# A change to a kernel

A Trainium2 kernel in raw Bass. Each change is traced through the code before it is run; then its result is given, and at the end why.

## The inputs

From the reference program:

~~~python
D_MODEL = 1024
BATCH = 1
SEQ = 256
DEPTH = 2
N_CONV_LAYERS = DEPTH // 2
N_ATTN_LAYERS = DEPTH - N_CONV_LAYERS
N_HEADS = 8
HEAD_DIM = D_MODEL // (2 * N_HEADS)
V_HEAD_DIM = 2 * HEAD_DIM
CONV_WIDTH = 31
FFN_CONV_WIDTH = 3
D_FF = ((8 * D_MODEL // 3 + 255) // 256) * 256
N_BUCKETS = 32
MAX_DISTANCE = 128
MAX_EXACT = N_BUCKETS // 2
Q_BLOCK = 128
EPS = 1e-6
N_MIXERS = 2
CHUNK = 64
RMS_EPS = 1e-6
RWKV_HEAD = 64
RWKV_HEADS = D_MODEL // RWKV_HEAD
DECAY_LORA = max(32, int(round(1.8 * D_MODEL ** 0.5 / 32)) * 32)
A_LORA = max(32, int(round(1.8 * D_MODEL ** 0.5 / 32)) * 32)
GATE_LORA = max(32, int(round(0.6 * D_MODEL ** 0.8 / 32)) * 32)
GN_EPS = 64e-5
N_SHIFT_MIX = 6
SGU_BLOCK = 128
D_SGU = D_MODEL
SGU_GROUPS = 8
SGU_GROUP_DIM = D_SGU // SGU_GROUPS
LN_EPS = 1e-5
D_FF_2 = -(-8 * D_MODEL // (3 * 256)) * 256
N_A = (DEPTH + 1) // N_MIXERS + (0 if N_MIXERS == 2 else 0)
N_B = DEPTH // N_MIXERS
_drawn_inputs = setup_inputs
def setup_inputs(seed=0):
    out = dict(first_inputs(seed))
    for name, value in second_inputs(seed + 1).items():
        if name != "x":
            out[name + "_2"] = value
    return out
def setup_inputs(seed=0):
    import zlib
    import numpy as np
    out = dict(_drawn_inputs(seed))
    spreads = {}
    factors = {'cm_b1': 2.966, 'rwkv_gn_b_2': 3.584, 'sgu_b_in_2': 4.847, 'sgu_ln_b_2': 8.0}
    for name, (base, spread) in spreads.items():
        noise = np.random.default_rng([zlib.crc32(name.encode()), seed]).standard_normal(out[name].shape)
        drawn = base * np.exp(spread * noise) if base else spread * noise
        out[name] = __import__('jax').numpy.asarray(drawn.astype(out[name].dtype))
    for name, factor in factors.items():
        out[name] = (out[name] * factor).astype(out[name].dtype)
    return out
~~~

## The kernel

This version passes the check below. Parts that the changes do not touch are left out, as marked.

~~~python
from contextlib import ExitStack
import math
import numpy as np
import concourse.bass as bass
from concourse import mybir
F32 = mybir.dt.float32
F32R = mybir.dt.float32r
ALU = mybir.AluOpType
ACT = mybir.ActivationFunctionType
AX_X = mybir.AxisListType.X
ds = bass.ds
P = 128
D = 1024
T = 256
# ... lines 15 to 18 left out
PE_TAPS = 16
# ... lines 20 to 57 left out
RIDES, LOADS_BEFORE = {}, {}
# ... lines 59 to 66 left out
def riders(name, i, r):
    if name not in RIDES:
        return []
    first, per, slots = RIDES[name]
    found = [(per * i + (first + j), j % slots, per // slots * i + (LOADS_BEFORE[name][j % slots] + j // slots + 1))
# ... lines 72 to 92 left out
CONSTS = [("ident", P), ("ones", P), ("eps", 3), ("heads", P), ("before", P), ("upto", P)] + [(f"level{n}", P) for n in range(7)] \
# ... lines 94 to 99 left out
NCONST = _at
EARLY = CCOL["heads"]
def constants():
# ... lines 103 to 107 left out
    put("ones", np.ones((P, P)))
# ... lines 109 to 119 left out
    put("whole_row", (np.arange(15)[None, :] == 7) * np.ones((P, 1)))
    put("future", np.repeat((np.arange(384)[None, :] < 127) * -1e30, 8, axis=0))
    return out
def program(nc, w8, w11, wmod, par, con, xin, relb, crow, lora_in, lora_out, sgu_ws, sgu_bs, out):
    scratch = nc.dram_tensor("rel_bias_rows", (HEADS, 384), F32, kind="Internal").ap()
    with ExitStack() as ctx:
        used = {}
        def S(name):
            if name not in used:
                used[name] = ctx.enter_context(nc.semaphore(name))
            return used[name]
# ... lines 131 to 145 left out
        con_sb = fixed("con_sb", [P, NCONST])
# ... lines 147 to 232 left out
        PS = [ctx.enter_context(nc.psum_tensor(f"ps{n}", [P, 512], F32)) for n in range(8)]
# ... lines 234 to 238 left out
        def const(name, width=P):
            return con_sb[:, CCOL[name]:CCOL[name] + width]
        eps, ln_eps, gn_eps = (con_sb[:, CCOL["eps"] + n:CCOL["eps"] + n + 1] for n in range(3))
        ident, ones, heads_ones = const("ident"), const("ones"), const("heads")
# ... lines 243 to 273 left out
        def wait(eng, sem, value):
            if isinstance(value, int) and value <= 0:
                return
            eng.wait_ge(sem, value)
# ... lines 278 to 297 left out
            eng.wait_ge(S("x_added_vector" if mine else "x_added_gpsimd"), len(of) * n + of.index(c) + 1)
        class Chain:
            def __init__(self, eng, sem):
                self.eng, self.sem, self.n = eng, sem, 0
            def add(self, ins):
                ins.then_inc(self.sem, 1)
                self.n += 1
            def sync(self, but=0):
                self.eng.wait_ge(self.sem, self.n - but)
            def link(self, ins):
                self.add(ins)
                self.sync()
        @block.sync
        def _(sp):
            sp.dma_start(cond[:], crow.to_broadcast([P, D])).then_inc(S("c_landed"), 16)
            def load_mod(m, s, slots):
                wait(sp, mod_done, slot_free(m, s) if isinstance(m, int) else m - (slots - 1))
                sp.dma_start(modraw[:, s], wmod[ds(m, 1)].rearrange("a p n -> p (a n)")).then_inc(mod_landed[s], 16)
            def load_unit(name, i, r):
                kt = TILES[name]
                src = w8 if kt == KT else w11
                wait(sp, lo_made, START[name] - 3 + r + 4 * i)
                sp.dma_start(raw[:, r, 0:kt * P], src[ds(OWN[name] + 4 * i + r, 1)].rearrange("a p n -> p (a n)")
                             ).then_inc(raw_landed[r], 16)
            def load_riders(name, i, r):
                for m, s, _ in riders(name, i, r):
                    load_mod(m, s, RIDES[name][2])
            def distance_biases():
                sp.wait_ge(S("bias_rows"), 1)
                sp.dma_start(scratch, xt[0:HEADS].rearrange("p a t -> p (a t)")[:, 0:384]).then_inc(S("rows_stored"), 16)
                sp.wait_ge(S("rows_stored"), 16)
                sp.wait_ge(mod_done, 96)
                skewed = bass.AP(tensor=scratch.tensor, offset=0, ap=[[1, P], [384, HEADS], [1, T]])
                sp.dma_start(biasrev[:], skewed).then_inc(S("bias_landed"), 16)
            def lora_weights():
                sp.wait_ge(evac_done, START["rw_r"])
                sp.dma_start(l1[:], lora_in.rearrange("p (c n) -> p c n", c=DC)).then_inc(S("lora_landed"), 16)
                sp.dma_start(l2[:], lora_out.rearrange("p (c n) -> p c n", c=3)).then_inc(S("lora_landed"), 16)
            def gating_weights():
                sp.wait_ge(evac_done, START["sgu_v"])
                sp.dma_start(wsr[:], sgu_ws.rearrange("p (g j) -> p g j", g=DC)).then_inc(S("sgu_landed"), 16)
                sp.dma_start(bsb[:].rearrange("p g i -> p (g i)"), sgu_bs.to_broadcast([P, D])
                             ).then_inc(S("sgu_landed"), 16)
            after_four = {"att_q": distance_biases, "rw_r": lora_weights,
                          "sgu_v": gating_weights}
            sp.dma_start(X[:], xin.rearrange("p (c t) -> p c t", c=DC)).then_inc(x_landed, 16)
            for m in range(MOD_START):
                load_mod(m, m % SLOTS, SLOTS)
                if m == 0:
                    sp.dma_start(con_sb[:, 0:EARLY], con[:, 0:EARLY]).then_inc(con_landed, 16)
                if m == 1:
                    sp.dma_start(par_sb[:], par).then_inc(par_landed, 16)
            for r in range(LEAD):
                load_unit("conv_up", 0, r)
            def body(name, i):
                for r in range(SLOTS):
                    if r >= LEAD or name != "conv_up" or not isinstance(i, int):
                        load_unit(name, i, r)
                    if r == SLOTS - 1:
                        rides = name, i, 0
                    elif isinstance(i, int) and i == 0:
                        before = NAMES[max(NAMES.index(name) - 1, 0)]
                        rides = before, COUNT[before] // SLOTS - 1, r + 1
                    else:
                        rides = name, i - 1, r + 1
                    if rides[0] != name or r == SLOTS - 1 or not isinstance(i, int) or i:
                        load_riders(*rides)
            for name in NAMES:
                if name == "conv_down":
                    sp.dma_start(con_sb[:, EARLY:NCONST], con[:, EARLY:NCONST]).then_inc(S("rest_landed"), 16)
                    sp.dma_start(small[0:32, 16:24], relb).then_inc(S("rest_landed"), 16)
                if name in after_four:
                    body(name, 0)
                    after_four[name]()
                    body(name, 1)
                else:
                    bodies(sp, name, lambda i, last: body(name, i), peel_first=True)
            for c in range(DC):
                wait_x(sp, 7, c)
                sp.dma_start(out[:, c * T:(c + 1) * T], X[:, c]).then_inc(S("stored"), 16)
            sp.wait_ge(S("stored"), 16 * DC)
        @block.tensor
        def _(pe):
            def keep_busy(n, bank, width=T):
                for _ in range(n):
                    pe.matmul(PS[bank][:, 0:width], ones, con_sb[:, 0:width], start=True, stop=True)
            def early_taps(c, q):
                pe.wait_ge(S("diags_made"), c + 1)
                pe.wait_ge(evac_done, 2 * c + 2)
                wait(pe, S("cv_ready"), c - 1)
                for j in range(PE_TAPS):
                    ins = pe.matmul(PS[5 + 2 * q][:, 0:T], diags[:, q, j],
                                    upad[:].rearrange("p c t -> p (c t)")[:, ds((PAD + T) * c + j, T)],
                                    start=(j == 0), stop=(j == PE_TAPS - 1))
                ins.then_inc(S("taps_done"), 1)
            def between_conv_units(i, r):
                if r % 2 == 0 and not (isinstance(i, int) and 2 * i + r // 2 == 0):
                    early_taps(2 * i + (r // 2 - 1), (r // 2 + 1) % 2)
            def layer(name, oh, ol, between=None, peel_first=False, fresh=False, beside=0):
                kt, start = TILES[name], START[name]
                down = kt == KT_DOWN
                def body(i, last):
                    for r in range(SLOTS):
                        u = start + 4 * i + r
                        k0 = kt * (r % 2) if down else 0
                        bank = PS[r - r % 2 if down else r]
                        pe.wait_ge(lo_made, u + 1)
                        if not (fresh and isinstance(i, int) and i == 0):
                            wait(pe, evac_done, u - 3)
                        elif r == 0:
                            pe.wait_ge(evac_done, start)
                        for k in range(kt):
                            if r == 0 or (down and r == 1):
                                pe.wait_ge(S("hidden_split") if down else operand_ready, ready_at[name] + k0 + k + 1)
                            w = slice(k * P, (k + 1) * P)
                            first = k == 0 and (not down or r % 2 == 0)
                            final = k == kt - 1 and (not down or r % 2 == 1)
                            pe.matmul(bank[:, 0:T], lo[:, r, w], oh[:, k0 + k], start=first, stop=False)
                            pe.matmul(bank[:, 0:T], hi[:, r, w], ol[:, k0 + k], start=False, stop=False)
                            ins = pe.matmul(bank[:, 0:T], hi[:, r, w], oh[:, k0 + k], start=False, stop=final)
                            if beside and isinstance(i, int) and i == 0 and r == 0 and k < kt - 1:
                                keep_busy(1, 7, beside)
                        ins.then_inc(mm_done, 1)
                        if between:
                            between(i, r)
                bodies(pe, name, body, peel_first=(start == 0) or peel_first)
            def sum_chunks(ready, base, src, columns, done):
                for c in range(DC):
                    if base and c:
                        keep_busy(1, 7)
                    pe.wait_ge(ready, base + c + 1)
                    ins = pe.matmul(STAT[:, columns:columns + T], ones, src[:, c], start=(c == 0), stop=(c == DC - 1))
                ins.then_inc(done, 1)
            def norm(n):
                sum_chunks(S("xsq_ready"), DC * n, SQ, T, S("xstat_done"))
            def first_layer(name, n):
                def between(i, r):
                    if isinstance(i, int) and i == 0 and r == 1:
                        pe.wait_ge(S("sq_added"), squares_added(n, True) + DC - 2)
                        pe.matmul(STAT[:, T:2 * T], ones, Y[:, 0], start=True, stop=False)
                        pe.wait_ge(S("xsq_ready"), DC * (n + 1))
                        pe.matmul(STAT[:, T:2 * T], ones, Y[:, DC - 1], start=False, stop=True
                                  ).then_inc(S("xstat_done"), 1)
                layer(name, OH, OL, between, peel_first=True, fresh=True, beside=T)
            def out_layer(name, oh, ol, n, then):
                layer(name, oh, ol)
                pe.wait_ge(S("sq_added"), squares_added(n, False) + DC - 2)
                pe.matmul(STAT[:, 0:T], ones, SQ[:, 0], start=True, stop=False)
                pe.wait_ge(S("ysq_ready"), DC * (n + 1))
                pe.matmul(STAT[:, 0:T], ones, SQ[:, DC - 1], start=False, stop=True).then_inc(S("ystat_done"), 1)
                keep_busy(then, 7)
            pe.wait_ge(con_landed, 16)
            norm(0)
            pe.wait_ge(mod_done, 11)
            keep_busy(14, 7)
            layer("conv_up", OH, OL, between_conv_units)
            keep_busy(5, 6)
            early_taps(DC - 1, 1)
            for c in range(DC):
                pe.wait_ge(S("cv_ready"), c + 1)
                ins = pe.matmul(STAT[:, 0:T], ones, cv[:, c], start=(c == 0), stop=(c == DC - 1))
            ins.then_inc(S("cv_sum"), 1)
            keep_busy(2, 0)
            for c in range(DC):
                pe.wait_ge(S("cvsq_ready"), c + 1)
                ins = pe.matmul(PS[6][:, 0:T], ones, SQ[:, c], start=(c == 0), stop=(c == DC - 1))
            ins.then_inc(S("cv_var"), 1)
            keep_busy(9, 0)
            out_layer("conv_down", OH, OL, 0, 0)
            pe.wait_ge(S("rest_landed"), 32)
            pe.matmul(PS[6][0:HEADS, 0:384], small[0:32, 16:24], con_sb[0:32, CCOL["bucket"]:CCOL["bucket"] + 384],
                      start=True, stop=True).then_inc(S("rows_done"), 1)
            keep_busy(15, 7)
            norm(1)
            keep_busy(8, 7)
            layer("ffn0_up", OH, OL, peel_first=True, beside=P)
            out_layer("ffn0_down", GH, GL, 1, 19)
            first_layer("att_v", 2)
            layer("att_k", OH, OL)
            def transposes(count, src, banks, copied, done):
                for g in range(count):
                    wait(pe, copied, g - len(banks) + 1)
                    for q in range(4):
                        ins = pe.transpose(PS[banks[g % len(banks)]][:, q * P:(q + 1) * P], src(g, q), ident)
                    ins.then_inc(done, 1)
            pe.wait_ge(evac_done, START["att_k"])
            transposes(4, lambda g, q: V[:, 4 * (g % 2) + q, (g // 2) * P:(g // 2 + 1) * P], (4, 5, 6, 7),
                       S("vt_copied"), S("vt_done"))
            layer("att_q", PH, PL)
            pe.wait_ge(evac_done, START["att_out"])
            pe.wait_ge(S("vt_copied"), 4)
            pe.matmul(PS[5][:, 0:2], ones, small[:, 2:4], start=True, stop=True).then_inc(S("lam_sum"), 1)
            NA = 2 * HEADS
            def scores(n):
                h, qb = n // 2, n % 2
                nk = P * (qb + 1)
                wait(pe, S("att_scaled"), n - 1)
                for c in range(2):
                    rows = slice(HEAD_DIM * c, HEAD_DIM * (c + 1))
                    ins = pe.matmul(PS[2 * (n % 2) + c][:, 0:nk], Q[rows, h, qb * P:(qb + 1) * P], K[rows, h, 0:nk],
                                    start=True, stop=True)
                ins.then_inc(S("att_scores"), 1)
            scores(0)
            for n in range(NA + 2):
                if n + 1 < NA:
# ... lines 503 to 519 stand in the diff
                    ins.then_inc(S("pv_done"), 1)
            for c in range(HEADS):
                pe.wait_ge(S("osq_ready"), c + 1)
                w = CCOL["whole_row"] + 7 - c
                ins = pe.matmul(PS[0][0:HEADS, 0:T], con_sb[:, w:w + HEADS], SQ[:, c], start=(c == 0), stop=(c == HEADS - 1))
            ins.then_inc(S("ostat_done"), 1)
            keep_busy(4, 7)
            pe.wait_ge(S("oinv_ready"), 1)
            for c in range(HEADS):
                wait(pe, S("o_normed"), c - 2)
                pe.matmul(PS[1 + c % 3][:, 0:T], ident[0:HEADS, c:c + 1].to_broadcast([HEADS, P]), inv[0:HEADS, 0],
                          start=True, stop=True).then_inc(S("o_spread"), 1)
            out_layer("att_out", OH, OL, 2, 8)
            norm(3)
            keep_busy(8, 7)
            layer("ffn1_up", OH, OL, peel_first=True, beside=P)
            out_layer("ffn1_down", GH, GL, 3, 8)
            norm(4)
            keep_busy(18, 7)
            layer("rw_r", OH, OL, peel_first=True, beside=P)
            pe.wait_ge(S("lora_landed"), 32)
            pe.wait_ge(evac_done, START["rw_k"])
            for j, (c0, width, bank, p0) in enumerate([(0, LORA, 0, 0), (LORA, LORA, 1, LORA), (2 * LORA, P, 2, 0),
                                                       (2 * LORA + P, P, 3, 0)]):
                src = min(j, 2)
                for k in range(DC):
                    pe.wait_ge(S("xs_ready"), 3 * k + src + 1)
                    ins = pe.matmul(PS[bank][p0:p0 + width, 0:T], l1[:, k, c0:c0 + width], xs[src][:, k],
                                    start=(k == 0), stop=(k == DC - 1))
                ins.then_inc(S("lora1_done"), 1)
            for j in range(3 * DC):
                c, b = divmod(j, 3)
                bank = PS[4 + j % 4]
                pe.wait_ge(S("lora1_used"), [1, 2, 4][b])
                wait(pe, S("lora2_used"), j - 3)
                if b == 0:
                    ins = pe.matmul(bank[:, 0:T], l2[0:LORA, 0, c * P:(c + 1) * P], root[0:LORA, 0], start=True, stop=True)
                elif b == 1:
                    ins = pe.matmul(bank[:, 0:T], l2[LORA:P, 0, c * P:(c + 1) * P], root[LORA:P, 0], start=True, stop=True)
                else:
                    pe.matmul(bank[:, 0:T], l2[:, 1, c * P:(c + 1) * P], root[:, 1], start=True, stop=False)
                    ins = pe.matmul(bank[:, 0:T], l2[:, 2, c * P:(c + 1) * P], inv[:, 0], start=False, stop=True)
                ins.then_inc(S("lora2_done"), 1)
            layer("rw_k", RH2, RL2)
            pe_groups = [slice(2 * g, 2 * g + 2) for g in range(4)]
            def half_sums(dst, src, c):
                w = CCOL["half_row"] + 14 - 2 * c
                return pe.matmul(dst, con_sb[:, w:w + RH], src, start=(c == 0), stop=(c == DC - 1))
            def spread_halves(dst, head_rows, rows, c):
                return pe.matmul(dst, head_rows[:, c * P:(c + 1) * P], rows, start=True, stop=True)
            def kk_squares(i, r):
                k = 4 * i + r
                if 1 <= k < 5:
                    pe.wait_ge(S("lora2_used"), 3 * DC)
                    pe.wait_ge(S("kksq_ready"), k)
                    for c in (2 * k - 2, 2 * k - 1):
                        ins = half_sums(PS[4][0:RH, 0:T], BON[:, c], c)
                    if k == 4:
                        ins.then_inc(S("kkstat_done"), 1)
                if 6 <= k:
                    pe.wait_ge(S("kkinv_ready"), 1)
                    pe.wait_ge(S("head_rows_made"), 1)
                    for c in range(4 * (k - 6), 4 * (k - 6) + 4):
                        wait(pe, S("kk_ready"), c - 2)
                        spread_halves(PS[5 + c % 3][:, 0:T], head_rows_k, inv[0:RH, 0], c).then_inc(S("kk_spread"), 1)
            layer("rw_v", OH, OL, kk_squares, peel_first=True)
            pe.wait_ge(evac_done, START["rw_out"])
            def rw_src(g, q):
                if g < 4:
                    return V_[:, 4 * (g % 2) + q, (g // 2) * P:(g // 2 + 1) * P]
                return (Bt_ if g < 6 else Kt_)[:, 4 * (g % 2) + q, 0:P]
            def turn(g):
                wait(pe, S("rwt_copied"), g - 3)
                for q in range(4):
                    ins = pe.transpose(PS[g % 4][:, q * P:(q + 1) * P], rw_src(g, q), ident)
                ins.then_inc(S("rwt_done"), 1)
            for g in range(4):
                turn(g)
            keep_busy(16, 4)
            pe.wait_ge(S("kk_ready"), DC)
# ... lines 600 to 607 left out
            def start_inverse(tb):
                for b in range(4):
                    n = 4 * tb + b
                    rows = slice(RN * (b % 2), RN * (b % 2 + 1))
                    if b < 2:
                        wait(pe, S("x_copied"), 24 * tb)
                    wait(pe, S("at_made"), n - 1)
# ... lines 615 to 619 left out
                for b in range(4):
                    n = 4 * tb + b
                    if b < 2:
                        wait(pe, S("t_added"), 24 * tb)
                    wait(pe, S("t0_copied"), n - 1)
                    keep_busy(1 if b else 3, 2 + b % 2)
# ... lines 626 to 629 left out
            def x_part(tb, step):
# ... lines 631 to 636 left out
                wait(pe, S("x_copied"), n - 1)
# ... lines 638 to 640 left out
            def tx_part(tb, step):
                n, b, w = 24 * tb + step, step % 4, 2 << (step // 4)
                pe.wait_ge(S("x_copied"), n + 1)
                wait(pe, S("t_added"), n - 1)
# ... lines 645 to 738 left out
            keep_busy(5, 7)
            pe.wait_ge(S("gninv_ready"), 1)
            pe.wait_ge(S("head_rows_made"), 2)
            for c in range(DC):
                wait(pe, S("gn_scaled"), c - 2)
# ... lines 744 to 750 left out
            def gate_sums(i, r):
                if 4 * i + r == 0:
                    pe.wait_ge(evac_done, START["sgu_u"])
                    for c in range(DC):
                        ins = pe.matmul(STAT[:, 0:T], ones, Vs_[:, c], start=(c == 0), stop=(c == DC - 1))
                    ins.then_inc(S("sv_sum"), 1)
                if 4 * i + r == 3:
                    pe.wait_ge(S("ws_copied"), 2)
                    for c in range(DC):
                        pe.wait_ge(S("svsq_ready"), c + 1)
                        ins = pe.matmul(PS[6][:, 0:T], ones, SQ[:, c], start=(c == 0), stop=(c == DC - 1))
                    ins.then_inc(S("sv_var"), 1)
            layer("sgu_u", OH, OL, gate_sums, peel_first=True)
            keep_busy(8, 0)
# ... lines 765 to 767 left out
            keep_busy(4, 0)
            pe.wait_ge(S("vnt_copied"), 4)
            pe.wait_ge(S("wsT_ready"), 1)
            for g in range(DC):
                wait(pe, S("sgu_used"), g - 1)
# ... lines 773 to 779 left out
        def _(act):
            def weights_hi(name, i, r, kt):
# ... lines 782 to 784 left out
                wait(act, mm_done, u - 3)
# ... lines 786 to 855 left out
            def conv_ffn_up(name, l):
                def evacuate(i, r, u):
# ... lines 858 to 862 left out
                    wait(act, S("prod_made"), pair - 1)
# ... lines 864 to 886 left out
            def diagonals(c, q):
                wait(act, S("taps_done"), c - 1)
# ... lines 889 to 897 left out
            def conv_up(i, r, u):
                if r % 2:
                    act.wait_ge(mm_done, u + 1)
                    c = 2 * i + r // 2
                    wait(act, evac_done, START["conv_up"] + 4 * i + r - 3)
# ... lines 903 to 941 left out
            for n in range(NA + 2):
                if n < NA:
                    nk, s = P * (n % 2 + 1), n % 2
                    act.wait_ge(S("att_negmax"), n + 1)
                    wait(act, S("att_probs"), n - 1)
# ... lines 947 to 950 left out
                if 1 <= n <= NA:
# ... lines 952 to 954 left out
                    wait(act, S("pv_done"), m - 1)
                    act.activation(aT[:, m % 2, 0:nk], PS[4 + m % 2][:, 0:nk], ACT.Copy).then_inc(S("aT_copied"), 1)
                if n >= 2:
                    m = n - 2
                    act.wait_ge(S("pv_done"), m + 1)
                    act.activation(O[:, m // 2, (m % 2) * P:(m % 2 + 1) * P], PS[6 + m % 2][:, 0:P], ACT.Copy
                                   ).then_inc(S("o_copied"), 1)
                    if m % 2:
                        act.wait_ge(S("o_copied"), m + 1)
# ... lines 964 to 1042 left out
            def x_copy(tb, step):
                n, b = 24 * tb + step, step % 4
                act.wait_ge(S("x_done"), n + 1)
                wait(act, S("tx_done"), n - 1)
                act.activation(flat(Xs[:, b % 2]), PS[b % 2][:, :], ACT.Copy).then_inc(S("x_copied"), 1)
            def z_copy(tb, b):
                n = 4 * tb + b
                act.wait_ge(S("z_done"), n + 1)
                wait(act, S("u_done"), n - 1)
                act.activation(Zs[:, b % 2], PS[bank_set(tb, b) + 3][:, 0:256], ACT.Copy).then_inc(S("z_copied"), 1)
            def u_copy(tb, b):
                n = 4 * tb + b
                act.wait_ge(S("u_done"), n + 1)
                wait(act, S("yc_done"), n - 1)
                wait(act, S("state_done"), min(n - 1, 4))
# ... lines 1058 to 1089 left out
            def gelu_out(dst, first, k):
                act.wait_ge(S("gelu_input"), first + k + 1)
# ... lines 1092 to 1129 left out
        def _(dve):
# ... lines 1131 to 1206 left out
            def modulation(first, count, done):
                dve.wait_ge(mod_done, done)
                chain.link(dve.tensor_tensor(mods[:, first:first + count], mod_sums[:, first:first + count],
                                             cols("mod_b", first, count), ALU.add))
# ... lines 1211 to 1246 left out
            def conv_up(i, r, u):
# ... lines 1248 to 1257 left out
                first = PE_TAPS
                chain.add(dve.tensor_scalar(sums[0], upad[:, c, first:first + T], col("cm_dw", first * DC + c),
                                            col("cm_dwb", c), ALU.mult, ALU.add))
                chain.add(dve.tensor_scalar(sums[1], upad[:, c, first + 1:first + 1 + T],
                                            col("cm_dw", (first + 1) * DC + c), None, ALU.mult))
                for j in range(first + 2, TAPS):
                    to = sums[(j - first) % 2]
# ... lines 1265 to 1291 left out
            dve.tensor_tensor(xt[0:HEADS].rearrange("p a t -> p (a t)")[:, 0:384], PS[6][0:HEADS, 0:384],
                              con_sb[0:HEADS, CCOL["future"]:CCOL["future"] + 384], ALU.add).then_inc(S("bias_rows"), 1)
            pair0 = {n: FC * k for k, n in enumerate(UP)}
            def product(q, pair, a, b):
                dve.wait_ge(S("silu_made"), pair + 1)
                wait(dve, S("hidden_split"), pair - 1)
# ... lines 1298 to 1376 left out
            for n in range(NA + 1):
                if n < NA:
                    h, qb, s = n // 2, n % 2, n % 2
                    nk = P * (qb + 1)
                    wait(dve, S("att_exp"), 2 * n - 2)
# ... lines 1382 to 1389 left out
                if n >= 1:
# ... lines 1391 to 1394 left out
                    wait(dve, S("aT_done"), m - 1)
# ... lines 1396 to 1439 left out
            for j in range(2 * DC):
                chain.add(dve.tensor_tensor_scan(cum[:, j, 1:P + 1], ones, W_[:, j // 2, (j % 2) * P:(j % 2 + 1) * P], 0.0,
# ... lines 1442 to 1492 left out
            def start_inverse(tb):
                for b in range(4):
                    dve.wait_ge(S("at_done"), 4 * tb + b + 1)
                    wait(dve, S("ml_made"), (20 + b + 1) * tb)
# ... lines 1497 to 1509 left out
            both = con_sb[:, CCOL["before"]:CCOL["before"] + 2 * P].unsqueeze(1).to_broadcast([P, 2, 2 * P])
            def gram_masks(tb, b):
                n, p = 4 * tb + b, bank_set(tb, b)
                dve.wait_ge(S("gram_done"), n + 1)
                wait(dve, S("yc_done"), n - 1)
# ... lines 1515 to 1519 left out
            def state_out(tb, b):
# ... lines 1521 to 1524 left out
                first = 8 * (b // 2) + b % 2
                dve.tensor_tensor(SZ[rows, first:first + 7:2],
# ... lines 1527 to 1620 left out
        def _(pool):
            def add_squares(x, ready, n, of_x):
                for c in range(1, DC - 1):
                    pool.wait_ge(ready, DC * n + c + 1)
                    wait(pool, S("sq_added"), squares_added(n, of_x) + c - 1)
# ... lines 1626 to 1685 left out
            for tb in range(2):
# ... lines 1687 to 1689 left out
                for step in range(24):
                    n, b = 24 * tb + step, step % 4
                    wait(pool, S("x_done"), n - 1)
# ... lines 1693 to 1711 left out
def kernel(**inputs):
# ... lines 1713 to 1745 left out
    first = np.concatenate([a["rwkv_w1_2"][0], a["rwkv_a1_2"][0], np.pad(a["rwkv_g1_2"][0], ((0, 0), (0, rest)))], 1)
    g2 = np.pad(a["rwkv_g2_2"][0], ((0, rest), (0, 0)))
    arrays = {
# ... lines 1749 to 1754 left out
        "lora_in": first.reshape(DC, P, 2 * LORA + 2 * P).transpose(1, 0, 2).reshape(P, -1),
# ... lines 1756 to 1770 left out
~~~

## The check

Each version is built for the chip and then run in the instruction-level simulator with its race detector on. The run must end, and the outputs must be finite and agree with the reference within bounds. A version can fail by a data race, a semaphore race, a deadlock, NaN or inf, wrong values, a read of memory that it has not written, or a refusal by the build. The simulator fills memory that was never written with NaN and refuses most reads of bytes that still belong to an earlier tile. The race detector takes semaphore waits and drains, with what follows from them, as order. Queue order serves between TensorE's matmuls and transposes, except in the row-tile case below; on another engine it does not order a compute instruction's write after an earlier compute instruction's read, whatever the distance. It also counts as data races, when nothing orders them, two engines on one PSUM bank and 32-partition quadrant, reads included; two matmuls from different row tiles of one tiling mode into one bank and quadrant; and two Pool instructions in which different Q7 cores both read or both write the same 16 partitions, the cores being counted from each operand's start partition. A wait on an engine's compute instruction covers its earlier compute instructions. Most reads of SBUF or PSUM bytes last written under another tensor's name are refused, padding included.

## Change 1, to the kernel above

~~~diff
--- before.py
+++ after.py
@@ -503,17 +503,19 @@
                     scores(n + 1)
                 if 1 <= n <= NA:
                     m = n - 1
+                    wait(pe, S("aT_copied"), m - 1)
+                    keep_busy(3 if m else 9, 4 + m % 2)
                     pe.wait_ge(S("att_probs"), m + 1)
                     if m == 1:
                         pe.wait_ge(S("lam_ready"), 1)
-                    wait(pe, S("aT_copied"), m - 1)
                     for kb in range(m % 2 + 1):
                         ins = pe.transpose(PS[4 + m % 2][:, kb * P:(kb + 1) * P], aa[:, m % 2, kb * P:(kb + 1) * P], ident)
                     ins.then_inc(S("aT_done"), 1)
                 if n >= 2:
                     m = n - 2
+                    wait(pe, S("o_copied"), m - 1)
+                    keep_busy(1, 6 + m % 2)
                     pe.wait_ge(S("aT_copied"), m + 1)
-                    wait(pe, S("o_copied"), m - 1)
                     for kb in range(m % 2 + 1):
                         ins = pe.matmul(PS[6 + m % 2][:, 0:P], VT[:, kb, (m // 2) * P:(m // 2 + 1) * P],
                                         aT[:, m % 2, kb * P:(kb + 1) * P], start=(kb == 0), stop=(kb == m % 2))
~~~

### Trace

1. Hunk, first part: in the `1 <= n <= NA` branch, `wait(pe, S("aT_copied"), m - 1)` moves ahead of the `att_probs` and `lam_ready` waits. After it comes `keep_busy(3 if m else 9, 4 + m % 2)`, writing columns 0:256 of PS[4] or PS[5].
   Second part: in the `n >= 2` branch, `wait(pe, S("o_copied"), m - 1)` moves ahead of `aT_copied >= m + 1`. After it comes `keep_busy(1, 6 + m % 2)`, writing columns 0:256 of PS[6] or PS[7]. No increment is added and no wait removed.

2. Operands. `keep_busy` issues `pe.matmul(PS[bank][:, 0:width], ones, con_sb[:, 0:width], start=True, stop=True)`. Con_sb columns 0:256 hold `ident` and `ones`, inside EARLY, and PE passed `con_landed` at its start. 256 fp32 columns are 1 KiB, within a bank. The call is legal and reads written bytes.

3. Banks 4 and 5 against the ACT reader. ACT reads `PS[4 + m % 2][:, 0:nk]` and increments `aT_copied` once per m.
   m=0: the wait value is -1 and is skipped. PS[4] was last read by the V transpose copy, covered by `pe.wait_ge(S("vt_copied"), 4)`. The layer att_q uses PS[0] to PS[3].
   m=2: waits `aT_copied >= 1`, so copy 0 from bank 4 is done before the three writes.
   m=9: waits 8, so copies 0 to 7 are done, bank 5's copy 7 among them.
   m=15: waits 14, covering copy 13 on bank 5. The moved wait stands before the new matmuls each time.

4. m=1 on PS[5]. The value is 0, so that wait is skipped. PS[5][:, 0:2] holds the result that increments `lam_sum`, and `pe.wait_ge(S("lam_ready"), 1)` now comes after the new writes. Can they meet the reader of the lambda sum?
   PE reaches this place at n=2. At n=1, with m=0, it already passed `att_probs >= 1`. The lines that form `aa` and lambda are left out. Printed lines still constrain them: for each m there is one `aa[:, m % 2]`, one transpose set and one product with VT into PS[6 + m % 2], copied straight into O. The two score maps of a head must therefore be combined with lambda before `aa` is finished, for m=0 too. Lambda comes from the PS[5] sum, so its PSUM read precedes the lambda value, which precedes `aa` 0, which precedes `att_probs` 1.
   In a version free of races that chain is made of waits, and a wait on an engine's compute instruction covers its earlier compute instructions. The read is ordered before the new writes through `att_probs >= 1`. This rests on the data flow, as the reader itself is not printed.

5. Banks 6 and 7. ACT reads `PS[6 + m % 2][:, 0:P]` and increments `o_copied`.
   m=0 and m=1: values -1 and 0 are skipped; earlier readers are the V transpose copies, covered by `vt_copied >= 4`.
   m=2: `o_copied >= 1`, bank 6's copy 0 is done. m=15: 14, bank 7's copy 13 is done. Each precedes the new write.

6. Deadlock from the reordering? At n=m+1, PE passed `aT_copied >= m - 1` already at n=m, where its product index was m-2. The first moved wait holds on arrival for m of 2 and more.
   The second: at n=m+2, `o_copied >= m - 1` needs ACT's copy m-2 in its iteration m. That iteration needs `att_negmax` m+1, from scores m; transposes m-1; and `pv_done` m-1, from product m-2. PE issued all of these. At m=15 the same holds for iteration 15. No increment lies between the swapped waits, and the set of waits is unchanged, so no cycle forms.

7. Do the fillers spoil values? The real work follows in the same bank: transposes, then products with `start=(kb == 0)`. The Trainium skill page on PSUM says the first matmul's flag clears the bits of the bank and overwrites, so filler sums are not added. Even m reads only columns 0:128, which its one transpose or product rewrites; odd m rewrites 0:256 in the transposes, and O takes only 0:128.

8. Order between TensorE writes. PSUM writes land in issue order, as the skill's PSUM page states. The fillers and transposes use 128 rows and so does VT; the 64-row score matmuls go to PS[0] to PS[3], so no different row tiles share a bank here. PE's lambda sum on PS[5] also spans all rows.

9. Weighing: the riskiest new access is the m=1 filler on PS[5] ahead of `lam_ready`, closed by the `att_probs >= 1` wait at m=0 together with lambda's use in `aa`. Every other bank is guarded by the moved wait. The forecast is a pass, with the unseen lambda lines as the remaining doubt.

Verdict before the run: it passes the check (chance of passing: 88 in 100).

### Result

The version passed the check. It also gave the right result on a Trainium2 chip.

## Why change 1 passed

A near version failed with a data race:

~~~text
PsumBankConflict: PSUM bank conflict (core 0): Activation READ(ps6) and the earlier PE WRITE(ps6) both use PSUM bank 6, partitions 0-31, and nothing orders them: the earlier instruction is PE instruction #3043 and engine Activation is only synchronized with PE instructions through #3038.
Prior Instruction I-2919 :  PE Matmult out=[dt.float32@ps6_set+256:[[512, 128], [1, 256]]] in=[dt.float32@con_sb_54_set:[[2352, 128], [1, 256]], dt.float32@con_sb_54_set+128:[[2352, 128], [1, 128]]] start_tensor_calc=True stop_tensor_calc=True tile_size=(128, 128) tile_position=(0, 0) 
[cut]
~~~

From that version to this one:

~~~diff
--- before.py
+++ after.py
@@ -379,7 +379,7 @@
         @block.tensor
         def _(pe):
-            def keep_busy(n, bank, width=T, first=0):
+            def keep_busy(n, bank, width=T):
                 for _ in range(n):
-                    pe.matmul(PS[bank][:, first:first + width], ones, con_sb[:, 0:width], start=True, stop=True)
+                    pe.matmul(PS[bank][:, 0:width], ones, con_sb[:, 0:width], start=True, stop=True)
             def early_taps(c, q):
                 pe.wait_ge(S("diags_made"), c + 1)
@@ -504,9 +504,9 @@
                 if 1 <= n <= NA:
                     m = n - 1
-                    keep_busy(3 if m else 9, 6, T, T)
+                    wait(pe, S("aT_copied"), m - 1)
+                    keep_busy(3 if m else 9, 4 + m % 2)
                     pe.wait_ge(S("att_probs"), m + 1)
                     if m == 1:
                         pe.wait_ge(S("lam_ready"), 1)
-                    wait(pe, S("aT_copied"), m - 1)
                     for kb in range(m % 2 + 1):
                         ins = pe.transpose(PS[4 + m % 2][:, kb * P:(kb + 1) * P], aa[:, m % 2, kb * P:(kb + 1) * P], ident)
@@ -514,7 +514,7 @@
                 if n >= 2:
                     m = n - 2
-                    keep_busy(1, 7, T, T)
+                    wait(pe, S("o_copied"), m - 1)
+                    keep_busy(1, 6 + m % 2)
                     pe.wait_ge(S("aT_copied"), m + 1)
-                    wait(pe, S("o_copied"), m - 1)
                     for kb in range(m % 2 + 1):
                         ins = pe.matmul(PS[6 + m % 2][:, 0:P], VT[:, kb, (m // 2) * P:(m // 2 + 1) * P],
~~~

The easiest place to break is a filler on a bank that Activation still reads. ACT copies `PS[4 + m % 2]` into `aT` and `PS[6 + m % 2]` into `O`. Each filler now goes to the bank that its own m is about to fill, behind `wait(pe, S("aT_copied"), m - 1)` or `wait(pe, S("o_copied"), m - 1)`. For m=2 the value is 1, so copy 0 has left the bank; for m=15 it is 14, so copy 13 has. For m=0 and m=1 these waits are skipped, and `pe.wait_ge(S("vt_copied"), 4)` covers the V transposes' banks. In the other direction, the `O` copy waits for `pv_done` at m+1, whose product follows the filler on PE.

The near version sent the first filler to bank 6, columns 256:512, for every m, with no wait before it that covers the latest `O` copies. The message shows that write as `ps6_set+256`, PE #3043, while Activation was synchronized only through #3038. The reader is likely the `O` copy from `PS[6 + m % 2][:, 0:P]`. Disjoint columns do not help: by the message and the Trainium skill's PSUM page, a conflict goes by bank and 32-partition quadrant. The fixed bank 7 of the second filler had a like gap for even m from 2 on: there `O` copy m-1 reads bank 7, and no wait before the filler covers it. The message does not name it.

The trace in hindsight. The forecast was right. Steps 3 and 5 decided it, with correct counts: 1 at m=2, 8 at m=9, 14 at m=15.

Step 9 is false in "Every other bank is guarded by the moved wait": at m=0 on banks 4 and 6 and at m=1 on bank 7 that wait is skipped, and `vt_copied >= 4` is the guard, as steps 3 and 5 say.

The trace left out the direction from filler to the next ACT read; for the `O` copies the printed `pv_done` wait at m+1 closes it. For the `aT` copies that wait is in left-out lines.

Step 4 rested on left-out lines for the reader of the lambda sum in PS[5]. The pass settles that doubt for the simulator's race detector, and the chip run gave the right result.

To carry over. When filler matmuls are added to keep TensorE busy, check that every reader of the target PSUM bank is ordered both before and after them, by bank and quadrant, since unused columns of a bank give no protection. Putting the filler in the bank about to be rewritten, after that bank's own release wait, met this here.
